# A change to a kernel

A Trainium2 kernel in raw Bass for eight cores. Each change is traced through the code before it is run; then its result is given, and at the end why.

## The inputs

From the reference program:

~~~python
D_MODEL = 1024
BATCH = 1
SEQ = 1024
DEPTH = 1
FOURIER_GROUPS = 8
FOURIER_GROUP_DIM = 128
FOURIER_WIDTH = FOURIER_GROUPS * FOURIER_GROUP_DIM
ATTN_HEAD_DIM = 64
N_HEADS = D_MODEL // (2 * ATTN_HEAD_DIM)
QK_WIDTH = N_HEADS * 2 * ATTN_HEAD_DIM
V_WIDTH = N_HEADS * 2 * ATTN_HEAD_DIM
IN_WIDTH = FOURIER_WIDTH + 2 * QK_WIDTH + V_WIDTH
N_BRANCHES = 2
D_FF = ((-(-8 * D_MODEL // 3) + 255) // 256) * 256
PLE_DIM = 256
Q_BLOCK = 128
RMS_EPS = 1e-6
kernel_name = "hybrid_fnet_diffattn_encoder_block"
_drawn_inputs = setup_inputs
def setup_inputs(seed: int = 0) -> dict:
    key = jax.random.key(seed)
    ks = jax.random.split(key, 24)
    f32 = jnp.float32
    def w(k, shape, fan_in):
        return jax.random.normal(k, shape, f32) * (fan_in ** -0.5)
    def gain(k, shape):
        return 1.0 + 0.02 * jax.random.normal(k, shape, f32)
    L = DEPTH
    return {
        "x": jax.random.normal(ks[0], (BATCH, SEQ, D_MODEL), f32),
        "p": jax.random.normal(ks[1], (DEPTH, BATCH, SEQ, PLE_DIM), f32),
        "g_mix": gain(ks[2], (L, D_MODEL)),
        "w_in": w(ks[3], (L, D_MODEL, IN_WIDTH), D_MODEL),
        "lambda_q1": 0.1 * jax.random.normal(ks[4], (L, ATTN_HEAD_DIM), f32),
        "lambda_k1": 0.1 * jax.random.normal(ks[5], (L, ATTN_HEAD_DIM), f32),
        "lambda_q2": 0.1 * jax.random.normal(ks[6], (L, ATTN_HEAD_DIM), f32),
        "lambda_k2": 0.1 * jax.random.normal(ks[7], (L, ATTN_HEAD_DIM), f32),
        "g_subln": gain(ks[8], (L, 2 * ATTN_HEAD_DIM)),
        "w_fourier_out": w(ks[9], (L, FOURIER_WIDTH, D_MODEL), FOURIER_WIDTH),
        "w_attn_out": w(ks[10], (L, V_WIDTH, D_MODEL), V_WIDTH),
        "w_branch_gate": w(ks[11], (L, D_MODEL, N_BRANCHES * D_MODEL), D_MODEL),
        "b_branch_gate": 0.02 * jax.random.normal(ks[12], (L, N_BRANCHES * D_MODEL), f32),
        "w_o": w(ks[13], (L, D_MODEL, D_MODEL), D_MODEL),
        "g_ffn": gain(ks[14], (L, D_MODEL)),
        "w_ffn_gate": w(ks[15], (L, D_MODEL, D_FF), D_MODEL),
        "w_ffn_up": w(ks[16], (L, D_MODEL, D_FF), D_MODEL),
        "w_ffn_down": w(ks[17], (L, D_FF, D_MODEL), D_FF),
        "g_ple": gain(ks[18], (L, D_MODEL)),
        "w_ple_gate": w(ks[19], (L, D_MODEL, D_MODEL), D_MODEL),
        "w_ple_proj": w(ks[20], (L, PLE_DIM, D_MODEL), PLE_DIM),
        "g_final": gain(ks[21], (D_MODEL,)),
    }
def setup_inputs(seed=0):
    import zlib
    import numpy as np
    out = dict(_drawn_inputs(seed))
    spreads = {}
    factors = {'g_mix': 3.477,
     'lambda_k1': 4.497,
     'lambda_q2': 4.742,
     'g_subln': 6.993,
     'b_branch_gate': 8.0,
     'g_ffn': 4.655,
     'g_ple': 8.0,
     'g_final': 2.75}
    for name, (base, spread) in spreads.items():
        noise = np.random.default_rng([zlib.crc32(name.encode()), seed]).standard_normal(out[name].shape)
        drawn = base * np.exp(spread * noise) if base else spread * noise
        out[name] = __import__('jax').numpy.asarray(drawn.astype(out[name].dtype))
    for name, factor in factors.items():
        out[name] = (out[name] * factor).astype(out[name].dtype)
    return out
~~~

## The kernel

This version passes the check below. Parts that the changes do not touch are left out, as marked.

~~~python
from contextlib import ExitStack
import concourse.bass as bass
from concourse import mybir
F32 = mybir.dt.float32
F32R = mybir.dt.float32r
ALU = mybir.AluOpType
ACT = mybir.ActivationFunctionType
CORES = 8
P = 128
SEQ = 1024
D = 1024
KT = D // P
TT = SEQ // P
HALF = 512
MIRROR = P // 2
GROUPS = 8
HEADS = 8
HD = 64
PAIRS = HEADS // 2
# ... lines 20 to 23 left out
NJ = -(-D_FF // HALF)
FF_WIDTH = [min(HALF, D_FF - HALF * j) for j in range(NJ)]
CHUNK = 1024
# ... lines 27 to 34 left out
    return 4 if kind in "VAO" else 2
def step_weights(s):
    kind, c = s[:2]
# ... lines 38 to 50 left out
    elif kind in ("FG", "FU"):
        chunks = column_chunks({"FG": "w_ffn_gate", "FU": "w_ffn_up"}[kind], HALF * c, FF_WIDTH[c])
    elif kind in COLUMNS:
# ... lines 54 to 59 left out
COLUMNS = {"Q": ("w_in", D), "U": ("w_in", 0), "G": ("w_branch_gate", 0), "F": ("w_fourier_out", 0),
           "A": ("w_attn_out", 0), "O": ("w_o", 0), "PG": ("w_ple_gate", 0)}
# ... lines 62 to 74 stand in the diff
        if p == 0:
            out += [("T", a, 0), ("S", b), ("T", a, 1)] + unit("G", 2)
# ... lines 77 to 93 left out
SCHEDULE = schedule()
STEP = {s: i for i, s in enumerate(SCHEDULE)}
STREAM, USER = [], []
FIRST, COUNT = {}, {}
# ... lines 98 to 102 left out
STREAM_AT = {j: n for n, j in enumerate(j for j in range(N_CHUNKS) if STREAM[j][0] != "x")}
MERGES = {("A", 0, 3): 0, ("A", 1, 3): 1}
# ... lines 105 to 112 stand in the diff
    _t = _s if _s[0] in "KV" else _s[:2]
    if _s[0] in "KV" or _s[0] in "QUGFO" and _s[2] == 0:
        TURN[_t] = len(TURN)
        TURN_BANK[_t] = 6 + TURN[_t] % 2
TURN_FREE = {t: max([0] + [TURN[o] + 1 for o in TURN if TURN[o] < TURN[t] and TURN_BANK[o] == TURN_BANK[t]]) for t in TURN}
# ... lines 118 to 123 stand in the diff
    done, count = {}, 0
# ... lines 125 to 131 left out
        done[s] = count
# ... lines 133 to 157 left out
        at = min(free, key=lambda a: free[a][0])
# ... lines 159 to 161 left out
LAST_S, LAST_V = ("S", HEADS - 1), ("V", PAIRS - 1, 3)
HI_POOL = [(64 + 4 * r, None, None) for r in range(HI_SLOTS)]
# ... lines 164 to 166 left out
HI_HOME = homes(HI_POOL, range(N_CHUNKS))
RAW_HOME = homes(RAW_POOL, [j for j in range(N_CHUNKS) if USER[j][0] != "PS"])
# ... lines 169 to 179 left out
def tiles(ap):
    return ap.rearrange("p (f c) -> p f c", c=P)
def encoder_layer(nc, x, xt, p, stream, cols_in, consts_in, g_mix, b_branch_gate, g_ffn, g_ple, g_final,
                  chan_in, pos_in, distance_in, out):
    ctx = ExitStack()
    with ctx:
        arena_bytes = 212736
        ctx.enter_context(nc.sbuf_tensor("arena", [P, arena_bytes // 4], F32))
        base = 16512
        def place(name, at, shape, dt=F32):
            size = 4
            for n in shape[1:]:
                size *= n
            assert at % 32 == 0 and at + size <= arena_bytes, (name, at, size)
            return nc.alloc_sbuf_tensor_at(name, shape, dt, offset=base + at)
        def sem(name):
            return ctx.enter_context(nc.semaphore(name))
        K = 1024
        h_hi = place("h_hi", 0, [P, TT, KT, P], F32R)
        h_lo = place("h_lo", 32 * K, [P, TT, KT, P], F32R)
        w_hi_buf = {at: place(f"w_hi{at}", at * K, [P, CHUNK], F32R) for at, _, _ in HI_POOL}
        w_raw = {at: place(f"w_raw{at}", at * K, [P, CHUNK]) for at, _, _ in RAW_POOL}
        w_lo_buf = {at: place(f"w_lo{at}", at * K, [P, CHUNK], F32R) for at, _, _ in RAW_POOL}
        xt_tiles = [place(f"xt_tile{k}", (144 + 4 * k) * K, [P, SEQ]) for k in range(KT)]
# ... lines 204 to 210 stand in the diff
        pos_raw = place("pos_raw", 192 * K, [P, SUMS, P])
        pos_lo = place("pos_lo", 192 * K, [P, SUMS, P], F32R)
        pos_hi = place("pos_hi", 196 * K, [P, SUMS, P], F32R)
        q_nat = place("q_nat", 196 * K, [P, D])
        gain_mix = place("gain_mix", 176 * K, [P, D])
        rstd_row = place("rstd_row", 188 * K, [P, SEQ])
        at_hi = place("at_hi", 160 * K, [P, KT, P], F32R)
# ... lines 218 to 235 stand in the diff
        gate_a = place("gate_a", 196 * K, [P, D])
# ... lines 237 to 240 left out
        v2 = place("v2", 144 * K, [P, TT, 2, 2 * P], F32R)
        probs = [place(f"probs{c}", (160 + 4 * c) * K, [P, SEQ]) for c in range(2)]
        wt_hi = place("wt_hi", 168 * K, [P, TT, P], F32R)
        wt_lo = place("wt_lo", 172 * K, [P, TT, P], F32R)
        distance = place("distance", 176 * K, [P, SEQ])
# ... lines 246 to 255 stand in the diff
        def column(name, n):
# ... lines 257 to 272 stand in the diff
        gain_final = place("gain_final", 140 * K, [P, D])
# ... lines 274 to 298 left out
        banks = ctx.enter_context(nc.psum_tensor("banks", [P, 8, HALF], F32))
        def bank(i, lo=0, hi=HALF):
            return banks[:, i, lo:hi]
        def half(n):
            return slice(n * HALF, (n + 1) * HALF)
        own = (slice(0, HD), slice(HD, P))
        x_in = [sem(f"x_in{t}") for t in range(TT)]
        xt_in = [sem(f"xt_in{k}") for k in range(KT)]
        gain_in, col_in, consts_ld, pos_ld = sem("gain_in"), sem("col_in"), sem("consts_ld"), sem("pos_ld")
        distance_ld, chan_ld, late_in = sem("distance_ld"), sem("chan_ld"), sem("late_in")
        bias_in = [sem(f"bias_in{n}") for n in range(2)]
        raw_in = {at: sem(f"raw_in{at}") for at in w_raw}
        w_hi, w_lo, chunk_done = sem("w_hi"), sem("w_lo"), sem("chunk_done")
# ... lines 312 to 318 stand in the diff
        k_scaleds, k_his, k_los, v_his = sem("k_scaleds"), sem("k_his"), sem("k_los"), sem("v_his")
        q_tp, q_his, q_los = sem("q_tp"), sem("q_his"), sem("q_los")
        lam_dots, lam_exped, lam_ready, sub_ready = sem("lam_dots"), sem("lam_exped"), sem("lam_ready"), sem("sub_ready")
        score_done, biased, max_ready, exped = sem("score_done"), sem("biased"), sem("max_ready"), sem("exped")
        inv_done, coef_done, diff_done = sem("inv_done"), sem("coef_done"), sem("diff_done")
        t_done, t_his, t_los = sem("t_done"), sem("t_his"), sem("t_los")
# ... lines 325 to 333 stand in the diff
        x_added, r_sq, r_summed, r_inv = sem("x_added"), sem("r_sq"), sem("r_summed"), sem("r_inv")
        silu_done, gu_done, d_half = sem("silu_done"), sem("gu_done"), sem("d_half")
        ple_sig, ple_mul, x3_done, x3g_done = sem("ple_sig"), sem("ple_mul"), sem("x3_done"), sem("x3g_done")
        y_done = [sem(f"y_done{n}") for n in range(2)]
        out_stored = sem("out_stored")
        block = ctx.enter_context(nc.Block())
        def ge(eng, s, value):
            if value > 0:
                eng.wait_ge(s, value)
        def product_done(s):
            kind, c = s[:2]
            if kind == "K":
                return k_done, 2 * c + s[2] + 1
            if kind == "V":
                return v_done, 4 * c + s[2] + 1
            if s == ("D", NJ - 1, 0):
                return d_half, 1
            return chunk_done, USED[s]
# ... lines 352 to 356 left out
        def turn_bank(s):
            return bank(TURN_BANK[turn_of(s)])
# ... lines 359 to 379 left out
        def _(sp):
# ... lines 381 to 387 left out
            def load_late():
# ... lines 389 to 391 left out
                sp.dma_start(p_raw[:], p).then_inc(late_in, 16)
                sp.dma_start(gain_ple[:], g_ple).then_inc(late_in, 16)
                sp.dma_start(gain_final[:], g_final).then_inc(late_in, 16)
            def load_channels():
# ... lines 396 to 402 stand in the diff
            keys0, keys1, values = FIRST["K", 0, 0], FIRST["K", 1, 0], FIRST["V", 0, 0]
# ... lines 404 to 411 left out
            for t in X_ORDER:
                if t != HALVES:
                    sp.wait_ge(n_lo, (x_home[t] - 144) // 4 + 1)
                sp.dma_start(x_tiles[t][:], x[t]).then_inc(x_in[t], 16)
# ... lines 416 to 422 stand in the diff
                load_chunk(j)
# ... lines 424 to 430 left out
        def _(pool):
            shifts = [0]
            def inverse_rms(rstd, mean, eps, done):
                n = shifts[0] = shifts[0] + 1
                nc.gpsimd.tensor_tensor(shifted[:, n - 1:n], mean, eps, ALU.add).then_inc(shift_done, 1)
# ... lines 436 to 451 stand in the diff
                kind, c = s[:2]
# ... lines 453 to 469 left out
        def _(act):
            made = [0]
            def chunk_hi(j):
                at, _, event = HI_HOME[j]
# ... lines 474 to 482 stand in the diff
                    nc.scalar.copy(w_hi_buf[at][:], x_tiles[c - 1][:]).then_inc(w_hi, 1)
# ... lines 484 to 486 left out
            def his_until(n):
                for j in range(made[0], n):
                    chunk_hi(j)
                made[0] = max(made[0], n)
# ... lines 491 to 504 stand in the diff
                                     scale=gain_col[:, k:k + 1]).then_inc(n_hi, 1)
            def keys_hi(s):
                c, part = s[1], half(s[2])
# ... lines 508 to 511 left out
            for k in range(KT):
                turned_hi(k)
# ... lines 514 to 555 stand in the diff
                        act.wait_ge(max_ready, 2 * c + i + 1)
                        nc.scalar.activation(probs[i][:], probs[i][:], ACT.Exp, bias=neg_max[:, col],
                                             scale=2.0 ** -(c + 1), accum_out=exp_sum[:, col]).then_inc(exped, 1)
# ... lines 559 to 569 left out
                elif kind == "AT":
                    act.wait_ge(at_done, c + 1)
# ... lines 572 to 589 stand in the diff
                    nc.scalar.activation(gate, gate, ACT.Sigmoid).then_inc(sig_done, 1)
# ... lines 591 to 622 left out
        def _(dve):
            made = [0]
            def lo_part(dst, src, hi):
                return nc.vector.tensor_tensor(dst, src, hi.bitcast(F32), ALU.subtract)
            def chunk_lo(j):
# ... lines 628 to 635 stand in the diff
                else:
                    at = RAW_HOME[j][0]
                    lo_part(w_lo_buf[at][:], w_raw[at][:], hi).then_inc(w_lo, 1)
            def los_until(n):
                for j in range(made[0], n):
# ... lines 641 to 650 stand in the diff
                                               gain_col[:, k:k + 1], h_hi[:, :, k, :].bitcast(F32),
                                               ALU.mult, ALU.subtract).then_inc(n_lo, 1)
            def keys_scaled(s):
                c, part = s[1], half(s[2])
# ... lines 655 to 664 left out
                    tiles(q_nat[:, half(c)]), tiles(turn_bank(("Q", c))), x_rstd[:, 0:1],
# ... lines 666 to 673 left out
            for k in range(KT):
                turned_lo(k)
# ... lines 676 to 691 stand in the diff
                dve.wait_ge(exped, 2 * h + 2)
# ... lines 693 to 696 left out
                    .then_inc(coef_done, 1)
# ... lines 698 to 725 stand in the diff
                    for n in range(2):
                        nc.vector.tensor_tensor(a_nat[:, half(n)], bank(4 + n), gain_mix[:, half(n)], ALU.mult)\
# ... lines 728 to 747 stand in the diff
                                                       ALU.add, ALU.subtract).then_inc(lam_ready, 1)
# ... lines 749 to 779 left out
                elif kind == "G" and s[2] == 1:
# ... lines 781 to 783 left out
                    nc.vector.scalar_tensor_tensor(gate, turn_bank(("G", c)), x_rstd[:, 0:1], gate,
                                                   ALU.mult, ALU.add).then_inc(turn_read, 1)
# ... lines 786 to 795 stand in the diff
                        part = (slice(None), slice(4 * n, 4 * n + 4), slice(None))
                        lo_part(ft_lo[part], tiles(bank(n)), ft_hi[part]).then_inc(ft_lod, 1)
# ... lines 798 to 855 left out
        def _(pe):
            def passes(out_ap, a_hi, a_lo, b_hi, b_lo, first, last):
                for q, (a, b) in enumerate(((a_hi, b_hi), (a_hi, b_lo), (a_lo, b_hi))):
                    ins = nc.tensor.matmul(out_ap, a, b, start=first and q == 0, stop=last and q == 2)
                return ins
# ... lines 861 to 890 left out
            def first_keys():
# ... lines 892 to 894 left out
                for k in range(KT):
                    pe.wait_ge(n_hi, k + 1)
                    for part, rows in ((0, h_hi), (1, h_hi), (0, h_lo)):
                        if part == 0 and rows is h_lo:
                            pe.wait_ge(n_lo, k + 1)
                        for s in FIRST_KEYS:
# ... lines 901 to 903 left out
                            ins = nc.tensor.matmul(tiles(turn_bank(s)), weights[c][part][:, k, :],
                                                   rows[:, 4 * n:4 * n + 4, k, :], start=k == 0 and part == 0 and rows is h_hi,
                                                   stop=k == KT - 1 and rows is h_lo)
# ... lines 907 to 928 stand in the diff
                if s in FIRST_KEYS:
                    continue
                if turn_of(s) is not None:
                    turn_starts(s)
# ... lines 933 to 939 stand in the diff
                    parts = [chunk(FIRST[kind, c, 0] + q, 2 * P) for q in range(2)]
                    for i in range(2):
                        t = 2 * s[2] + i
                        for k in range(KT):
                            hi, lo = parts[k // 4]
# ... lines 945 to 960 left out
                elif kind == "UT":
                    pe.wait_ge(turn_read, TURN["U", c] + 1)
                    transposes(2 + c, u_nat[:, half(c)], 4, ut_done)
# ... lines 964 to 977 stand in the diff
                    columns(s, turn_bank(("F", c)), ft_hi, ft_lo)
# ... lines 979 to 985 stand in the diff
# ... lines 986 to 1096 left out
def shape_constants(c):
    import numpy as np
# ... lines 1099 to 1119 stand in the diff
    import numpy as _np
# ... lines 1121 to 1124 left out
    for j, at in STREAM_AT.items():
        name, k, n, c0, width = STREAM[j]
        part = _np.asarray(inputs[name])[0, k * P:(k + n) * P, c0:c0 + width]
        stream[at] = part.reshape(n, P, width).transpose(1, 0, 2).reshape(P, CHUNK)
    x, p = _np.asarray(inputs["x"])[0], _np.asarray(inputs["p"])[0, 0]
    def rows(a):
        a = _np.asarray(a).reshape(1, -1)
        return _np.broadcast_to(a, (P, a.shape[1]))
    shared = {f"in_{n}_dram": _np.ascontiguousarray(rows(inputs[n])) for n in ROWS}
    g_cols = _np.asarray(inputs["g_mix"]).reshape(KT, P).T
    lams = [rows(inputs[f"lambda_{n}"]) for n in ("q1", "k1", "q2", "k2")]
# ... lines 1136 to 1143 stand in the diff
                     "in_cols_dram": _np.ascontiguousarray(cols), "in_consts_dram": _np.ascontiguousarray(consts),
# ... lines 1145 to 1155 left out
~~~

## The check

Each version is built for the chip and then run in the instruction-level simulator with its race detector on. The run must end, and the outputs must be finite and agree with the reference within bounds. A version can fail by a data race, a semaphore race, a deadlock, NaN or inf, wrong values, a read of memory that it has not written, or a refusal by the build. The simulator fills memory that was never written with NaN and refuses most reads of bytes that still belong to an earlier tile.

## Change 1, to the kernel above

~~~diff
--- before.py
+++ after.py
@@ -62,13 +62,14 @@
 FIRST_KEYS = [("K", c, n) for c in range(2) for n in range(2)]
 HALVES = TT // 2
 SUMS = HALVES + 1
+SQUARES_DVE = (HALVES - 2, HALVES - 1)
 X_ORDER = [t for n in range(HALVES) for t in (HALVES + n, n)]
 def schedule():
     def unit(kind, c):
         return [(kind, c, n) for n in range(parts(kind))]
-    out = FIRST_KEYS + [("V", 0, 0), ("V", 0, 1), ("PS", 0), ("RT", 0)] + [("PS", t) for t in range(1, SUMS)]
-    out += [("V", 0, 2), ("AT", 0), ("AT", 1)] + unit("Q", 0) + unit("U", 0) + unit("Q", 1) + [("QT", 0)]
-    out += unit("U", 1) + [("QT", 1), ("UT", 0)] + unit("G", 0) + [("UT", 1)] + unit("G", 1)
+    out = FIRST_KEYS + [("V", 0, 0), ("V", 0, 1), ("PS", 0), ("PS", 1), ("PS", 2), ("RT", 0), ("PS", 3), ("RT", 1), ("PS", 4)]
+    out += [("Q", 0, 0), ("AT", 0), ("Q", 0, 1), ("AT", 1)] + unit("U", 0) + unit("Q", 1) + [("QT", 0)]
+    out += unit("U", 1) + [("QT", 1), ("UT", 0)] + unit("G", 0) + [("UT", 1), ("V", 0, 2)] + unit("G", 1)
     out += [("CH", 0), ("V", 0, 3), ("S", 0)] + unit("F", 0) + unit("F", 1)
     for p in range(PAIRS):
         a, b = 2 * p, 2 * p + 1
@@ -105,8 +106,9 @@
 MAKES_CHUNKS = {_s: _after[0][-1] != "T" and _after[0] not in ("CH", "OS", "ON")
                 and _after not in MERGES and _second not in MERGES
                 for _s, _after, _second in zip(SCHEDULE, SCHEDULE[1:] + [("end",)], SCHEDULE[2:] + [("end",)] * 2)}
-TURN = {s: n for n, s in enumerate([("V", 0, 0), ("V", 0, 1)] + FIRST_KEYS)}
-TURN_BANK = dict(zip(TURN, (0, 1, 6, 7, 2, 3)))
+KEYS_OF_HALF = [[("K", c, n) for c in range(2)] for n in range(2)]
+TURN = {s: n for n, s in enumerate([("V", 0, 0), ("V", 0, 1)] + KEYS_OF_HALF[0] + KEYS_OF_HALF[1])}
+TURN_BANK = dict(zip(TURN, (0, 1, 6, 2, 7, 3)))
 for _s in SCHEDULE:
     if _s in TURN:
         continue
@@ -118,6 +120,7 @@
 GATES = {("G", 1, 0): 0, ("V", 0, 3): 1, ("A", 1, 1): 2, ("G", 3, 1): 3}
 T_AT = {s: n for n, s in enumerate(s for s in SCHEDULE if s[0] == "T")}
 K_AT = {s: n for n, s in enumerate(s for s in TURN if s[0] == "K")}
+SQ_AT = {t: n for on in (False, True) for n, t in enumerate(t for t in X_ORDER if (t in SQUARES_DVE) == on)}
 ST_AT = {s: n for n, s in enumerate(s for s in SCHEDULE if s[0] in ("oT", "mT", "x1T", "pT", "gT", "x2T"))}
 ST_BANK = {"oT": (2, 3), "mT": (2, 3), "x1T": (0, 1), "pT": (4,), "gT": (6, 7) * 3, "x2T": (6, 7)}
 def used_up():
@@ -204,7 +207,6 @@
         x_home = {HALVES: 180, **{t: 160 + 4 * t for t in range(HALVES)},
                   **{HALVES + t: 144 + 4 * t for t in range(1, HALVES)}}
         x_tiles = [place(f"x_tile{t}", x_home[t] * K, [P, D]) for t in range(TT)]
-        x_signed = [place("x_signed0", 144 * K, [P, D])] + x_tiles[HALVES + 1:]
         xs_of = [HALVES] + list(range(HALVES))
         xs_lo = [place(f"xs_lo{c}", x_home[t] * K, [P, D], F32R) for c, t in enumerate(xs_of)]
         x_squares = [place(f"x_squares{r}", (128 + 4 * r) * K, [P, D]) for r in range(4)]
@@ -218,18 +220,13 @@
         at_lo = place("at_lo", 164 * K, [P, KT, P], F32R)
         a_nat = place("a_nat", 172 * K, [P, D])
         u_nat = place("u_nat", 168 * K, [P, D])
-        ut = place("ut", 172 * K, [P, GROUPS, P])
-        b1_hi = place("b1_hi", 160 * K, [P, GROUPS, P], F32R)
-        b2_hi = place("b2_hi", 164 * K, [P, GROUPS, P], F32R)
-        b1 = place("b1", 176 * K, [P, GROUPS, P])
-        b1_lo = place("b1_lo", 176 * K, [P, GROUPS, P], F32R)
-        b2 = place("b2", 196 * K, [P, GROUPS, P])
-        b2_lo = place("b2_lo", 196 * K, [P, GROUPS, P], F32R)
-        mixed = place("mixed", 168 * K, [P, GROUPS, MIRROR])
-        kept = place("kept", 170 * K, [P, GROUPS, MIRROR])
-        chan_raw = place("chan_raw", 192 * K, [P, 2, P])
-        chan_lo = place("chan_lo", 192 * K, [P, 2, P], F32R)
-        chan_hi = place("chan_hi", 193 * K, [P, 2, P], F32R)
+        cos_hi = place("cos_hi", 160 * K, [P, GROUPS, 2, MIRROR], F32R)
+        cos_lo = place("cos_lo", 172 * K, [P, GROUPS, 2, MIRROR], F32R)
+        sin_hi = place("sin_hi", 164 * K, [P, GROUPS, MIRROR], F32R)
+        sin_lo = place("sin_lo", 166 * K, [P, GROUPS, MIRROR], F32R)
+        chan_raw = place("chan_raw", 192 * K, [P, 3, P])
+        chan_lo = place("chan_lo", 192 * K, [P, 3, P], F32R)
+        chan_hi = place("chan_hi", 194 * K, [P, 3, P], F32R)
         ft_hi = place("ft_hi", 168 * K, [P, KT, P], F32R)
         ft_lo = place("ft_lo", 172 * K, [P, KT, P], F32R)
         gate_f = place("gate_f", 200 * K, [P, D])
@@ -246,10 +243,9 @@
         q_hi = place("q_hi", 180 * K, [P, HEADS, P], F32R)
         q_lo = place("q_lo", 184 * K, [P, HEADS, P], F32R)
         o_nat = place("o_nat", 200 * K, [P, D])
-        consts = place("consts", 204 * K, [P, 2 * P + 4 * HD + MIRROR])
+        consts = place("consts", 204 * K, [P, 2 * P + 4 * HD])
         ident, sub_gain = consts[:, 0:P], consts[:, P:2 * P]
         lam_rows = [consts[:, 2 * P + HD * r:2 * P + HD * (r + 1)] for r in range(4)]
-        mask = consts[:, 2 * P + 4 * HD:2 * P + 4 * HD + MIRROR]
         o_part = place("o_part", 205 * K, [P, P])
         o_sum = place("o_sum", 205 * K + 512, [P, P])
         used = [206 * K + 256]
@@ -257,16 +253,20 @@
             used[0] += 32 * (-(-n // 8))
             return place(name, used[0] - 32 * (-(-n // 8)), [P, n])
         x_mean, x_rstd, x_sign = column("x_mean", TT), column("x_rstd", TT), column("x_sign", HALVES)
-        cols = column("cols", KT + HEADS + HALVES)
+        x_ratio, slots, slot_part = column("x_ratio", HALVES), column("slots", 2 * GROUPS), column("slot_part", GROUPS)
+        cols = column("cols", KT + HEADS + HALVES + 2)
         gain_col, q_scale = cols[:, 0:KT], cols[:, KT:KT + HEADS]
         sign_in = cols[:, KT + HEADS:KT + HEADS + HALVES]
+        paired = cols[:, KT + HEADS + HALVES:KT + HEADS + HALVES + 1]
+        single = cols[:, KT + HEADS + HALVES + 1:KT + HEADS + HALVES + 2]
         row_max, neg_max, exp_sum = column("row_max", 16), column("neg_max", 16), column("exp_sum", 16)
         inv_sum, coef, o_eps = column("inv_sum", HEADS), column("coef", HEADS), column("o_eps", HEADS)
         o_mean, o_rstd = column("o_mean", HEADS), column("o_rstd", HEADS)
         lam_exp, lam_dot, neg_lam = column("lam_exp", 2), column("lam_dot", 2), column("neg_lam", 1)
         r_mean, r_rstd = column("r_mean", 4), column("r_rstd", 4)
         r_sum, shifted = column("r_sum", 1), column("shifted", TT + HEADS + 3)
-        neg_half, eps_col = column("neg_half", 1), column("eps_col", 1)
+        neg_half, eps_col, half_col = column("neg_half", 1), column("eps_col", 1), column("half_col", 1)
+        x_root = column("x_root", HALVES)
         x_own = place("x_own", 128 * K, [P, D])
         gain_ffn = place("gain_ffn", 132 * K, [P, D])
         gain_ple = place("gain_ple", 136 * K, [P, D])
@@ -312,7 +312,7 @@
         x_sq, x_inv = sem("x_sq"), sem("x_inv")
         pool_ready, shift_done = sem("pool_ready"), sem("shift_done")
         n_hi, n_lo, rstd_turned, rstd_ready = sem("n_hi"), sem("n_lo"), sem("rstd_turned"), sem("rstd_ready")
-        signed, x_signs, combed = sem("signed"), sem("x_signs"), sem("combed")
+        x_roots, x_sqd, x_signs, x_ratios, combed = sem("x_roots"), sem("x_sqd"), sem("x_signs"), sem("x_ratios"), sem("combed")
         pos_hid, pos_lod = sem("pos_hid"), sem("pos_lod")
         a_done, a_copied = sem("a_done"), sem("a_copied")
         k_done, v_done, turn_read = sem("k_done"), sem("v_done"), sem("turn_read")
@@ -325,9 +325,9 @@
         pv_done, o_parted, o_summed = sem("pv_done"), sem("o_parted"), sem("o_summed")
         o_sq, o_inv, o_done = sem("o_sq"), sem("o_inv"), sem("o_done")
         at_done, at_hid, at_lod = sem("at_done"), sem("at_hid"), sem("at_lod")
-        chan_hid, chan_lod, ut_done, ut_copied = sem("chan_hid"), sem("chan_lod"), sem("ut_done"), sem("ut_copied")
-        fold_step, b_done, b_hid = sem("fold_step"), sem("b_done"), sem("b_hid")
-        b1_lod, b2_lod = sem("b1_lod"), sem("b2_lod")
+        chan_hid, chan_lod, ut_done = sem("chan_hid"), sem("chan_lod"), sem("ut_done")
+        ut_hid, ut_lod, slot_step = sem("ut_hid"), sem("ut_lod"), sem("slot_step")
+        slot_done, slot_hid, slot_lod = sem("slot_done"), sem("slot_hid"), sem("slot_lod")
         ch_done, ft_hid, ft_lod = sem("ch_done"), sem("ft_hid"), sem("ft_lod")
         st_done, st_his, st_los = sem("st_done"), sem("st_his"), sem("st_los")
         sig_done, gated, m_done, xg_done = sem("sig_done"), sem("gated"), sem("m_done"), sem("xg_done")
@@ -396,7 +396,8 @@
                 sp.wait_ge(a_done, SUMS + 1)
                 sp.dma_start(chan_raw[:], chan_in).then_inc(chan_ld, 16)
             def load_distance():
-                sp.wait_ge(ch_done, 2)
+                sp.wait_ge(a_copied, 2)
+                sp.wait_ge(q_tp, 2)
                 sp.dma_start(distance[:], distance_in).then_inc(distance_ld, 16)
                 load_bias(1, gate_a)
             sp.dma_start(cols[:], cols_in).then_inc(col_in, 16)
@@ -416,7 +417,7 @@
                 if t == HALVES:
                     sp.dma_start(consts[:], consts_in).then_inc(consts_ld, 16)
             sp.dma_start(gain_mix[:], g_mix).then_inc(gain_in, 16)
-            early = [(STEP["PS", SUMS - 1], load_channels), (STEP["CH", 0], load_distance), (STEP[LAST_S], load_late)]
+            early = [(STEP["PS", SUMS - 1], load_channels), (STEP["QT", 1], load_distance), (STEP[LAST_S], load_late)]
             for n, j in enumerate(sorted(set(RAW_HOME) - {keys0, keys1, values, values + 1})):
                 while early and RAW_HOME[j][1] >= early[0][0]:
                     early.pop(0)[1]()
@@ -436,16 +437,23 @@
                 pool.wait_ge(shift_done, n)
                 nc.gpsimd.tensor_tensor(rstd, shifted[:, n - 1:n], neg_half[:], ALU.pow).then_inc(done, 1)
             nc.gpsimd.memset(neg_half[:], -0.5).then_inc(pool_ready, 1)
+            nc.gpsimd.memset(half_col[:], 0.5).then_inc(pool_ready, 1)
             nc.gpsimd.memset(eps_col[:], EPS).then_inc(pool_ready, 1)
-            pool.wait_ge(pool_ready, 2)
+            pool.wait_ge(pool_ready, 3)
             pool.wait_ge(col_in, 16)
             for n, t in enumerate(X_ORDER):
-                pool.wait_ge(x_sq, n + 1)
+                pool.wait_ge(x_sqd if t in SQUARES_DVE else x_sq, SQ_AT[t] + 1)
                 inverse_rms(x_rstd[:, t:t + 1], x_mean[:, t:t + 1], eps_col[:], x_inv)
                 if t >= HALVES:
                     pool.wait_ge(x_inv, n + 1)
                     nc.gpsimd.tensor_tensor(x_sign[:, t - HALVES:t - HALVES + 1], x_rstd[:, t:t + 1],
                                             sign_in[:, t - HALVES:t - HALVES + 1], ALU.mult).then_inc(x_signs, 1)
+                else:
+                    nc.gpsimd.tensor_tensor(x_root[:, t:t + 1], shifted[:, n:n + 1], half_col[:], ALU.pow).then_inc(x_roots, 1)
+                    pool.wait_ge(x_signs, t + 1)
+                    pool.wait_ge(x_roots, t + 1)
+                    nc.gpsimd.tensor_tensor(x_ratio[:, t:t + 1], x_sign[:, t:t + 1], x_root[:, t:t + 1], ALU.mult)\
+                        .then_inc(x_ratios, 1)
             pool.wait_ge(consts_ld, 16)
             nc.gpsimd.tensor_scalar(sub_gain, sub_gain, 1.0 - LAMBDA_INIT, None, ALU.mult).then_inc(sub_ready, 1)
             for s in SCHEDULE:
@@ -474,9 +482,8 @@
                 if event:
                     act.wait_ge(signal[event[0]], event[1])
                 if USER[j] == ("PS", 0):
-                    act.wait_ge(x_inv, 1)
-                    nc.scalar.activation(w_hi_buf[at][:], x_tiles[HALVES][:], ACT.Copy,
-                                         scale=x_rstd[:, HALVES:HALVES + 1]).then_inc(w_hi, 1)
+                    act.wait_ge(x_in[HALVES], 16)
+                    nc.scalar.copy(w_hi_buf[at][:], x_tiles[HALVES][:]).then_inc(w_hi, 1)
                 elif USER[j][0] == "PS":
                     c = USER[j][1]
                     act.wait_ge(combed, c)
@@ -491,14 +498,26 @@
             def square(src, dst, mean, done, width=D):
                 nc.scalar.activation(dst, src, ACT.Square, scale=width ** -0.5, accum_out=mean).then_inc(done, 1)
             def square_x(t):
-                n = X_ORDER.index(t)
+                n = SQ_AT[t]
                 ge(act, x_sq, n - 3)
                 act.wait_ge(x_in[t], 16)
                 square(x_tiles[t][:], x_squares[n % 4][:], x_mean[:, t:t + 1], x_sq)
-            def sign_x(t):
-                act.wait_ge(x_signs, t + 1)
-                nc.scalar.activation(x_signed[t][:], x_tiles[HALVES + t][:], ACT.Copy, scale=x_sign[:, t:t + 1])\
-                    .then_inc(signed, 1)
+            def position_hi(c):
+                t = xs_of[c]
+                act.wait_ge(pos_ld, 16)
+                act.wait_ge(x_inv, X_ORDER.index(t) + 1)
+                nc.scalar.activation(pos_hi[:, c, :], pos_raw[:, c, :], ACT.Copy, scale=x_rstd[:, t:t + 1])\
+                    .then_inc(pos_hid, 1)
+            def values_hi(s):
+                act.wait_ge(*product_done(s))
+                if s[1] == 0 and s[2]:
+                    act.wait_ge(combed, s[2] + 1)
+                ge(act, pv_done, 2 * s[1])
+                for i in range(2):
+                    t = 2 * s[2] + i
+                    ins = nc.scalar.activation(v2[:, t, 0, :], turn_bank(s)[:, 2 * P * i:2 * P * (i + 1)],
+                                               ACT.Copy, scale=x_rstd[:, t:t + 1])
+                ins.then_inc(v_his, 1)
             def turned_hi(k):
                 act.wait_ge(xt_in[k], 16)
                 nc.scalar.activation(h_hi[:, :, k, :], xt_tiles[k][:].rearrange("p (t n) -> p t n", n=P), ACT.Copy,
@@ -514,42 +533,38 @@
                 if k == 0:
                     his_until(2)
             his_until(4)
-            act.wait_ge(pos_ld, 16)
-            nc.scalar.copy(pos_hi[:], pos_raw[:]).then_inc(pos_hid, 1)
-            for t in range(HALVES):
-                square_x(HALVES + t)
-                square_x(t)
-                if t == 0:
-                    his_until(5)
-                    act.wait_ge(n_lo, 1)
-                sign_x(t)
-                if t:
-                    his_until(5 + t)
-            his_until(5 + HALVES)
+            square_x(4)
+            his_until(5)
+            square_x(0)
+            square_x(5)
+            position_hi(0)
+            square_x(1)
+            his_until(6)
+            position_hi(1)
+            square_x(6)
+            his_until(7)
+            position_hi(2)
+            square_x(7)
+            values_hi(("V", 0, 0))
+            his_until(8)
+            position_hi(3)
+            his_until(9)
+            position_hi(4)
             for s in SCHEDULE:
                 kind, c = s[:2]
                 if kind == "K" and c >= 2:
                     keys_hi(s)
                 elif kind == "RT":
-                    for n in range(2):
-                        act.wait_ge(rstd_turned, n + 1)
-                        nc.scalar.copy(rstd_row[:, half(n)], bank(n)).then_inc(rstd_ready, 1)
-                    for keys in FIRST_KEYS:
+                    act.wait_ge(rstd_turned, c + 1)
+                    nc.scalar.copy(rstd_row[:, half(c)], bank(c)).then_inc(rstd_ready, 1)
+                    for keys in KEYS_OF_HALF[c]:
                         keys_hi(keys)
                 elif kind == "QT":
                     act.wait_ge(q_tp, c + 1)
                     heads = slice(4 * c, 4 * c + 4)
                     nc.scalar.copy(q_hi[:, heads, :], tiles(bank(4 + c))).then_inc(q_his, 1)
-                elif kind == "V":
-                    act.wait_ge(*product_done(s))
-                    if c == 0:
-                        act.wait_ge(combed, s[2] + 1)
-                    ge(act, pv_done, 2 * c)
-                    for i in range(2):
-                        t = 2 * s[2] + i
-                        ins = nc.scalar.activation(v2[:, t, 0, :], turn_bank(s)[:, 2 * P * i:2 * P * (i + 1)],
-                                                   ACT.Copy, scale=x_rstd[:, t:t + 1])
-                    ins.then_inc(v_his, 1)
+                elif kind == "V" and s != ("V", 0, 0):
+                    values_hi(s)
                 elif kind == "S":
                     for i in range(2):
                         col = slice(2 * c + i, 2 * c + i + 1)
@@ -572,18 +587,22 @@
                     nc.scalar.copy(at_hi[:, 4 * c:4 * c + 4, :], tiles(bank(c))).then_inc(at_hid, 1)
                 elif kind == "UT":
                     act.wait_ge(ut_done, c + 1)
-                    nc.scalar.copy(ut[:, 4 * c:4 * c + 4, :], tiles(bank(2 + c))).then_inc(ut_copied, 1)
+                    waves = tiles(bank(2 + c))
+                    part = slice(4 * c, 4 * c + 4)
+                    nc.scalar.copy(cos_hi[:, part, :, :],
+                                   waves[:, :, 0:MIRROR].unsqueeze(2).broadcast_to([P, 4, 2, MIRROR])).then_inc(ut_hid, 1)
+                    nc.scalar.copy(sin_hi[:, part, :], waves[:, :, MIRROR:P]).then_inc(ut_hid, 1)
                     if c == 1:
                         act.wait_ge(chan_ld, 16)
                         nc.scalar.copy(chan_hi[:], chan_raw[:]).then_inc(chan_hid, 1)
+                        act.wait_ge(slot_done, 2)
+                        act.wait_ge(ut_lod, 4)
+                        nc.scalar.copy(cos_hi[:, :, 1, 0:1], slots[:, 0:GROUPS].unsqueeze(2)).then_inc(slot_hid, 1)
+                        nc.scalar.copy(sin_hi[:, :, 0:1], slots[:, GROUPS:].unsqueeze(2)).then_inc(slot_hid, 1)
                 elif kind == "CH":
                     for n in range(2):
                         act.wait_ge(ch_done, n + 1)
                         nc.scalar.copy(ft_hi[:, 4 * n:4 * n + 4, :], tiles(bank(n))).then_inc(ft_hid, 1)
-                elif s == ("G", 1, 0):
-                    for n, (src, dst) in enumerate(((b1, b1_hi), (b2, b2_hi))):
-                        act.wait_ge(b_done, n + 1)
-                        nc.scalar.copy(dst[:], src[:]).then_inc(b_hid, 1)
                 if s in GATES:
                     act.wait_ge(turn_read, TURN["G", GATES[s]] + 1)
                     gate = gates[GATES[s] // 2][:, half(GATES[s] % 2)]
@@ -628,8 +647,7 @@
                 hi = w_hi_buf[HI_HOME[j][0]][:]
                 dve.wait_ge(w_hi, j + 1)
                 if USER[j] == ("PS", 0):
-                    nc.vector.scalar_tensor_tensor(xs_lo[0][:], x_tiles[HALVES][:], x_rstd[:, HALVES:HALVES + 1],
-                                                   hi.bitcast(F32), ALU.mult, ALU.subtract).then_inc(w_lo, 1)
+                    lo_part(xs_lo[0][:], x_tiles[HALVES][:], hi).then_inc(w_lo, 1)
                 elif USER[j][0] == "PS":
                     c = USER[j][1]
                     lo_part(xs_lo[c][:], x_tiles[c - 1][:], hi).then_inc(w_lo, 1)
@@ -641,10 +659,28 @@
                     chunk_lo(j)
                 made[0] = max(made[0], n)
             def comb(t):
-                dve.wait_ge(signed, t + 1)
-                dve.wait_ge(x_inv, 2 * t + 2)
-                nc.vector.scalar_tensor_tensor(x_tiles[t][:], x_tiles[t][:], x_rstd[:, t:t + 1], x_signed[t][:],
+                dve.wait_ge(x_ratios, t + 1)
+                if t in SQUARES_DVE:
+                    dve.wait_ge(x_sqd, SQ_AT[t] + 1)
+                nc.vector.scalar_tensor_tensor(x_tiles[t][:], x_tiles[HALVES + t][:], x_ratio[:, t:t + 1], x_tiles[t][:],
                                                ALU.mult, ALU.add).then_inc(combed, 1)
+            def square_x(t):
+                dve.wait_ge(x_in[t], 16)
+                nc.vector.tensor_tensor_reduce(x_squares[2 + SQ_AT[t]][:], x_tiles[t][:], x_tiles[t][:], 1.0 / D, 0.0,
+                                               ALU.mult, ALU.add, x_mean[:, t:t + 1]).then_inc(x_sqd, 1)
+            def position_lo(c):
+                t = xs_of[c]
+                dve.wait_ge(pos_hid, c + 1)
+                nc.vector.scalar_tensor_tensor(pos_lo[:, c, :], pos_raw[:, c, :], x_rstd[:, t:t + 1],
+                                               pos_hi[:, c, :].bitcast(F32), ALU.mult, ALU.subtract).then_inc(pos_lod, 1)
+            def values_lo(s):
+                dve.wait_ge(v_his, 4 * s[1] + s[2] + 1)
+                for i in range(2):
+                    t = 2 * s[2] + i
+                    ins = nc.vector.scalar_tensor_tensor(
+                        v2[:, t, 1, :], turn_bank(s)[:, 2 * P * i:2 * P * (i + 1)], x_rstd[:, t:t + 1],
+                        v2[:, t, 0, :].bitcast(F32), ALU.mult, ALU.subtract)
+                ins.then_inc(turn_read, 1)
             def turned_lo(k):
                 dve.wait_ge(n_hi, k + 1)
                 nc.vector.scalar_tensor_tensor(h_lo[:, :, k, :], xt_tiles[k][:].rearrange("p (t n) -> p t n", n=P),
@@ -676,16 +712,27 @@
                 if k == 0:
                     los_until(2)
             los_until(4)
-            dve.wait_ge(pos_hid, 1)
-            lo_part(pos_lo[:], pos_raw[:], pos_hi[:]).then_inc(pos_lod, 1)
             dve.wait_ge(consts_ld, 16)
             for r in range(2):
                 nc.vector.tensor_tensor_reduce(lam_rows[2 * r], lam_rows[2 * r], lam_rows[2 * r + 1], 1.0, 0.0,
                                                ALU.mult, ALU.add, lam_dot[:, r:r + 1]).then_inc(lam_dots, 1)
-            for t in range(HALVES):
-                comb(t)
-                los_until(5 + t)
-            los_until(5 + HALVES)
+            comb(0)
+            los_until(5)
+            position_lo(0)
+            los_until(6)
+            comb(1)
+            position_lo(1)
+            square_x(2)
+            los_until(7)
+            comb(2)
+            position_lo(2)
+            square_x(3)
+            values_lo(("V", 0, 0))
+            los_until(8)
+            comb(3)
+            position_lo(3)
+            los_until(9)
+            position_lo(4)
             def diff(h):
                 sum0, sum1 = exp_sum[:, 2 * h:2 * h + 1], exp_sum[:, 2 * h + 1:2 * h + 2]
                 col = slice(h, h + 1)
@@ -698,28 +745,32 @@
                 dve.wait_ge(coef_done, h + 1)
                 nc.vector.scalar_tensor_tensor(probs[0][:], probs[1][:], coef[:, col], probs[0][:],
                                                ALU.mult, ALU.add).then_inc(diff_done, 1)
-            def fold():
-                cos, sin = ut[:, :, 0:MIRROR], ut[:, :, MIRROR:P]
-                m = mask.unsqueeze(1).broadcast_to([P, GROUPS, MIRROR])
-                nc.vector.tensor_tensor(b2[:, :, MIRROR:P], sin, m, ALU.mult).then_inc(fold_step, 1)
-                nc.vector.tensor_tensor(mixed[:], cos, m, ALU.mult).then_inc(fold_step, 1)
-                nc.vector.tensor_copy(b1[:, :, 0:MIRROR], cos)
-                dve.wait_ge(fold_step, 2)
-                nc.vector.tensor_tensor(kept[:], sin, b2[:, :, MIRROR:P], ALU.subtract).then_inc(fold_step, 1)
-                dve.wait_ge(fold_step, 3)
-                nc.vector.tensor_tensor(b1[:, :, MIRROR:P], mixed[:], kept[:], ALU.add).then_inc(b_done, 1)
-                nc.vector.tensor_scalar(b2[:, :, 0:MIRROR], b2[:, :, MIRROR:P], -1.0, None, ALU.mult)\
-                    .then_inc(b_done, 1)
+            def slot_values():
+                first = banks[:, 2:4, :].rearrange("p b (f c) -> p b f c", c=P)
+                cos, sin = first[:, :, :, 0], first[:, :, :, MIRROR]
+                def pairs(ap):
+                    return ap.rearrange("p (b f) -> p b f", b=2)
+                nc.vector.tensor_scalar(pairs(slot_part[:]), cos, paired, None, ALU.mult).then_inc(slot_step, 1)
+                nc.vector.tensor_scalar(pairs(slots[:, GROUPS:]), sin, paired, None, ALU.mult).then_inc(slot_done, 1)
+                dve.wait_ge(slot_step, 1)
+                nc.vector.scalar_tensor_tensor(pairs(slots[:, 0:GROUPS]), sin, single, pairs(slot_part[:]),
+                                               ALU.mult, ALU.add).then_inc(slot_done, 1)
+            def slot_lows():
+                dve.wait_ge(slot_hid, 2)
+                dve.wait_ge(ut_lod, 4)
+                for lo, hi, part in ((cos_lo[:, :, 1, 0:1], cos_hi[:, :, 1, 0:1], slots[:, 0:GROUPS]),
+                                     (sin_lo[:, :, 0:1], sin_hi[:, :, 0:1], slots[:, GROUPS:])):
+                    lo_part(lo, part.unsqueeze(2), hi).then_inc(slot_lod, 1)
             for s in SCHEDULE:
                 kind, c = s[:2]
                 if kind == "K" and c >= 2:
                     keys_scaled(s)
                 elif kind == "RT":
-                    dve.wait_ge(rstd_ready, 2)
-                    for keys in FIRST_KEYS:
+                    dve.wait_ge(rstd_ready, c + 1)
+                    for keys in KEYS_OF_HALF[c]:
                         keys_scaled(keys)
                 elif s == ("PS", SUMS - 1):
-                    for keys in FIRST_KEYS:
+                    for keys in KEYS_OF_HALF[0] + KEYS_OF_HALF[1]:
                         keys_lo(keys)
                     dve.wait_ge(gain_in, 16)
                     dve.wait_ge(a_done, SUMS + 1)
@@ -728,20 +779,10 @@
                             .then_inc(a_copied, 1)
                 elif kind == "Q" and s[2] == 1:
                     queries(c)
-                elif s == ("G", 1, 0):
-                    for n, (src, hi, lo, done) in enumerate(((b1, b1_hi, b1_lo, b1_lod), (b2, b2_hi, b2_lo, b2_lod))):
-                        dve.wait_ge(b_hid, n + 1)
-                        lo_part(lo[:], src[:], hi[:]).then_inc(done, 1)
                 elif kind == "QT":
                     query_los(c)
-                elif kind == "V":
-                    dve.wait_ge(v_his, 4 * c + s[2] + 1)
-                    for i in range(2):
-                        t = 2 * s[2] + i
-                        ins = nc.vector.scalar_tensor_tensor(
-                            v2[:, t, 1, :], turn_bank(s)[:, 2 * P * i:2 * P * (i + 1)], x_rstd[:, t:t + 1],
-                            v2[:, t, 0, :].bitcast(F32), ALU.mult, ALU.subtract)
-                    ins.then_inc(turn_read, 1)
+                elif kind == "V" and s != ("V", 0, 0):
+                    values_lo(s)
                     if s == ("V", 0, 3):
                         dve.wait_ge(lam_exped, 1)
                         nc.vector.scalar_tensor_tensor(neg_lam[:], lam_exp[:, 1:2], -LAMBDA_INIT, lam_exp[:, 0:1],
@@ -786,10 +827,19 @@
                 elif kind == "U" and s[2] == 1:
                     dve.wait_ge(*product_done(s))
                     nc.vector.tensor_copy(u_nat[:, half(c)], turn_bank(("U", c))).then_inc(turn_read, 1)
-                elif kind == "UT" and c == 1:
-                    dve.wait_ge(ut_copied, 2)
-                    dve.wait_ge(chan_ld, 16)
-                    fold()
+                elif kind == "UT":
+                    waves = tiles(bank(2 + c))
+                    part = slice(4 * c, 4 * c + 4)
+                    if c == 1:
+                        dve.wait_ge(ut_done, 2)
+                        slot_values()
+                    dve.wait_ge(ut_hid, 2 * c + 1)
+                    lo_part(cos_lo[:, part, :, :], waves[:, :, 0:MIRROR].unsqueeze(2).broadcast_to([P, 4, 2, MIRROR]),
+                            cos_hi[:, part, :, :]).then_inc(ut_lod, 1)
+                    dve.wait_ge(ut_hid, 2 * c + 2)
+                    lo_part(sin_lo[:, part, :], waves[:, :, MIRROR:P], sin_hi[:, part, :]).then_inc(ut_lod, 1)
+                    if c == 1:
+                        slot_lows()
                 elif kind == "CH":
                     for n in range(2):
                         dve.wait_ge(ft_hid, n + 1)
@@ -907,22 +957,21 @@
                             if k == KT - 1 and rows is h_lo:
                                 ins.then_inc(k_done, 1)
             def position_sums(t):
-                pe.wait_ge(pos_lod, 1)
+                pe.wait_ge(pos_lod, t + 1)
                 hi, lo = chunk(FIRST["PS", t], D)
                 for n in range(2):
                     ins = passes(bank(4 + n), pos_hi[:, t, :], pos_lo[:, t, :], hi[:, 0, half(n)], lo[:, 0, half(n)],
                                  t == 0, t == SUMS - 1)
                     if t == SUMS - 1 or n == 1:
                         ins.then_inc(a_done, 1)
-            def rstd_turns():
+            def rstd_turns(n):
                 pe.wait_ge(consts_ld, 16)
                 pe.wait_ge(x_inv, TT)
-                pe.wait_ge(turn_read, 2)
-                for t in range(TT):
-                    ins = nc.tensor.transpose(bank(t // 4, t % 4 * P, (t % 4 + 1) * P),
+                pe.wait_ge(turn_read, n + 1)
+                for t in range(4 * n, 4 * n + 4):
+                    ins = nc.tensor.transpose(bank(n, t % 4 * P, (t % 4 + 1) * P),
                                               x_rstd[:, t:t + 1].broadcast_to([P, P]), ident)
-                    if t % 4 == 3:
-                        ins.then_inc(rstd_turned, 1)
+                ins.then_inc(rstd_turned, 1)
             first_keys()
             for s in SCHEDULE:
                 kind, c = s[:2]
@@ -933,7 +982,7 @@
                 if kind == "K":
                     keys(s)
                 elif kind == "RT":
-                    rstd_turns()
+                    rstd_turns(c)
                 elif kind == "PS":
                     position_sums(c)
                 elif kind == "V":
@@ -964,14 +1013,16 @@
                 elif kind == "G":
                     columns(s, turn_bank(("G", c)), own_hi, own_lo)
                 elif kind == "CH":
-                    pe.wait_ge(b1_lod, 1)
-                    pe.wait_ge(b2_lod, 1)
+                    pe.wait_ge(slot_lod, 2)
                     pe.wait_ge(chan_lod, 1)
                     for n in range(2):
                         groups = slice(4 * n, 4 * n + 4)
-                        for trig, (hi, lo) in enumerate(((b1_hi, b1_lo), (b2_hi, b2_lo))):
-                            ins = passes(tiles(bank(n)), chan_hi[:, trig, :], chan_lo[:, trig, :], hi[:, groups, :],
-                                         lo[:, groups, :], trig == 0, trig == 1)
+                        sums = tiles(bank(n))
+                        passes(bank(n).rearrange("p (f s c) -> p f s c", s=2, c=MIRROR), chan_hi[:, 0, :], chan_lo[:, 0, :],
+                               cos_hi[:, groups, :, :], cos_lo[:, groups, :, :], True, False)
+                        for side in range(2):
+                            ins = passes(sums[:, :, side * MIRROR:(side + 1) * MIRROR], chan_hi[:, 1 + side, :],
+                                         chan_lo[:, 1 + side, :], sin_hi[:, groups, :], sin_lo[:, groups, :], False, True)
                         ins.then_inc(ch_done, 1)
                 elif kind == "F":
                     pe.wait_ge(ft_lod, 2)
@@ -979,7 +1030,7 @@
                 elif kind == "S":
                     if c == 0:
                         pe.wait_ge(ft_lod, 2)
-                        pe.wait_ge(ut_copied, 2)
+                        pe.wait_ge(slot_lod, 2)
                         pe.wait_ge(q_los, 2)
                     ge(pe, biased, 2 * c)
                     pe.wait_ge(k_los, K_AT["K", c, 1] + 1)
@@ -1099,21 +1150,21 @@
     mine, order = np.array(core_tokens(c)), np.array(token_order(c))
     row = np.arange(P)
     turn = 2 * np.pi * (np.outer(row, row) % P) / P
-    chan = np.stack([np.cos(turn), np.sin(turn)], 1) / np.sqrt(P)
+    chan = np.stack([np.cos(turn), -np.sin(turn), np.sin(turn)], 1) / np.sqrt(P)
     lone = np.array([(n + SEQ // 2) % SEQ in set(core_tokens(c)) for n in mine])
     sign = np.full((P, HALVES), -1.0 if mine[0] % 2 else 1.0)
     sign[lone, 0] = 0
     counted = np.concatenate([order[SEQ // 2:SEQ // 2 + P], order[:SEQ // 2]])
     turn = 2 * np.pi * (np.outer(counted, mine) % SEQ) / SEQ
     pos = np.concatenate([np.cos(turn[:, :MIRROR]), np.sin(turn[:, :MIRROR])], 1)
-    mask = np.ones((P, MIRROR))
+    paired = np.ones((P, 1))
     if c == 0:
         pos[:, MIRROR] = np.cos(turn[:, MIRROR])
-        mask[:, 0] = 0
+        paired[:] = 0
     pos[:P][~lone] = 0
     pos = (pos / np.sqrt(SEQ)).reshape(SUMS, P, P).transpose(1, 0, 2)
     q_scale = HD ** -0.5 * 2.0 ** np.arange(1, HEADS + 1)
-    out = {"ident": np.eye(P), "mask": mask, "sign": sign, "q_scale": np.repeat(q_scale[None], P, 0), "chan": chan,
+    out = {"ident": np.eye(P), "paired": paired, "sign": sign, "q_scale": np.repeat(q_scale[None], P, 0), "chan": chan,
            "pos": pos, "distance": -np.abs(mine[:, None] - order[None, :])}
     return {k: np.ascontiguousarray(v, dtype=np.float32) for k, v in out.items()}
 def kernel(**inputs):
@@ -1136,8 +1187,8 @@
     maps = []
     for c in range(CORES):
         fixed = shape_constants(c)
-        cols = _np.concatenate([g_cols, fixed["q_scale"], fixed["sign"]], 1)
-        consts = _np.concatenate([fixed["ident"], rows(inputs["g_subln"]), *lams, fixed["mask"]], 1)
+        cols = _np.concatenate([g_cols, fixed["q_scale"], fixed["sign"], fixed["paired"], 1 - fixed["paired"]], 1)
+        consts = _np.concatenate([fixed["ident"], rows(inputs["g_subln"]), *lams], 1)
         maps.append({"in_x_dram": _np.ascontiguousarray(x[token_order(c)].reshape(TT, P, D)),
                      "in_xt_dram": _np.ascontiguousarray(x[token_order(c)].T.reshape(KT, P, SEQ)),
                      "in_p_dram": _np.ascontiguousarray(p[core_tokens(c)]), "in_stream_dram": stream,
~~~

### Trace

1. The hunks, in order.
- Schedule: RT splits into RT0 and RT1, AT0/AT1 interleave with Q0, V(0,2) moves behind UT1.
- TURN and its banks become V00:0, V01:1, K00:6, K10:2, K01:7, K11:3. SQ_AT is new.
- Places: x_signed, ut, b1/b2, mixed and kept go. cos_hi 160K, sin_hi 164K, sin_lo 166K, cos_lo 172K and a three-matrix chan at 192K/194K come in.
- Columns: the mask leaves consts. x_ratio, slots, slot_part, half_col, x_root, paired and single are new.
- Semaphores: x_sqd, x_roots, x_ratios, ut_hid, ut_lod and slot_* are new.
- SP: load_distance fires at QT1. Pool: square roots and ratios.
- ACT/DVE: new prologue, per-column pos hi/lo, UT split, slot columns. PE: CH and RT rewritten. Host: chan, paired, consts.

2. Space for columns. The start is 206K+256 = 211200. x_mean, x_rstd and x_sign take 96; x_ratio, slots and slot_part 128; cols (22 floats) 96; three of 16 floats 192; five of HEADS 160; three lambda columns 96; r_mean and r_rstd 64; r_sum 32; shifted 96; three constants 96; x_root 32. The sum is 1088, so the end is 212288, below 212736. consts is now 512 floats and ends at 206K.

3. Squares. X_ORDER is 4,0,5,1,6,2,7,3. ACT squares 4,0,5,1,6,7, with SQ_AT 0..5 in that order; DVE squares 2,3 with 0,1. Pool at t=2 waits `x_sqd` 1, at t=7 `x_sq` 6, at t=3 `x_sqd` 2, and all are reachable. Scratch: DVE writes x_squares[2] and [3], which ACT used for t=5 and t=1. DVE passes comb(1) first, and `x_ratios` 2 follows Pool n=3, which waited `x_sq` 4. ACT n=4,5 use buffers 0,1 behind `ge(act, x_sq, n - 3)`.

4. Ratios. Pool reads `shifted[:, n:n+1]`, the element that inverse_rms wrote at that n and waited for by shift_done. For t=0 it waits x_signs 1 (from t=4) and x_roots 1; for t=3, 4 and 4. `pool_ready` 3 covers half_col. Mathematically x_t + x_{t+4}·sign·rstd_{t+4}/rstd_t, scaled by rstd_t in pos, gives the old comb. PS0 is raw x with pos scaled by rstd_4.

5. Prologue progress. ACT: his 6 needs combed 1, and DVE's comb(0) needs only x_sq 2, already issued by ACT. position_lo(1) needs ACT's position_hi(1), which needs x_inv 2. his 7 needs comb(1), before which DVE waits w_hi 6. values_hi(V00) needs PE's first keys and values, fed by los_until(4). his 8 needs comb(2), which sits before values_lo(V00) on DVE and needs DVE's own square_x(2). his 9 needs comb(3), whose preceding los_until(8) needs w_hi 8. No cycle.

6. Does comb(0) lose x_tile4? `los_until(5)` writes xs_lo[0] on the same 180K bytes that comb(0) reads, with no wait on combed in between. The write is by a later DVE instruction; the Trainium skill's PSUM page says the queue is strict FIFO, and its Vector page that the next op does not start until the pipe is empty. Its warning concerns read-after-write, and this is write-after-read. ACT's square of tile 4 finished before x_sq 1, which lies behind x_ratios 1. The order likely holds, with some doubt about the detector's strictness.

7. v2 against tiles. V00 writes 144K–148K, formerly xt_tile0. The removed `act.wait_ge(n_lo, 1)` is replaced by product_done(V00), since PE's first keys wait n_lo 8. V01 writes 148K–152K, x_tile5, after combed 2; V02 waits combed 3 and V03 combed 4. x_rstd 0 and 1 are covered by position_hi(2), which waited x_inv 4; 2 and 3 by position_hi(4), x_inv 8.

8. Turn order. turn_read increments follow V00, V01, then RT0's K00,K10, then RT1's K01,K11, which equals TURN. Q0 is turn 6 in bank 6 and waits 3; U0 is turn 7 in bank 7 and waits 5. Then Q1 8, U1 9, G0 10, V02 11, G1 12; DVE reads G0 at (G,0,1), before V02. k_done still counts K00,K01,K10,K11 in PE order, as product_done assumes. S0 waits K_AT[K01]+1 = 3. The bodies of keys_hi, keys_scaled and keys_lo are left out.

9. RT. `rstd_turns(n)` writes bank n after turn_read n+1, and V's ACT read precedes DVE's. AT later writes banks 0 and 1 behind a_copied, which DVE reaches after rstd_ready 2. Q0's open group sits in bank 6 while AT uses 0 and 1, so its flags survive.

10. Overlays in UT. cos_hi, sin_hi and sin_lo cover at_hi/at_lo; U1's matmuls precede UT0 on PE, so ut_done implies they ended. cos_lo replaces a_nat, already transposed. u_nat at 168K–172K is not overwritten by UT. ft_lo's first half, 172K–174K, equals cos_lo groups 0..3, free at ch_done 1; the second half waits for ft_hid 2. chan_hi ends at 195.5K, and load_channels waits a_done 6. The line that increments chan_lod is left out.

11. Distance. 176K held gain_mix, read before a_copied 2; gate_a at 196K held q_nat, read before q_tp 2. Both are waited. A raw chunk released at or after QT1 serves a later step, so SP's wait blocks nothing earlier.

12. Slot columns. ACT overwrites column 0 after `ut_lod` 4 and slot_done 2; DVE's slot_lows waits slot_hid 2 and ut_lod 4. slot_part is read after slot_step 1. Shapes: pairs [P,2,4] against first[...,0] [P,2,4]; lows are [P,8,1] on all three. Each operation has one PSUM input at most. Values: on core 0 paired=0, so the sine term is 0, side 1 column 0 is u[64], and side 0 column 0 is u[0]. Elsewhere paired=1 keeps both.

13. CH. The first pass starts the whole bank over [4,2,64] outputs; the sine passes add with start False onto each 64-column side. Side 0 uses -sin, side 1 +sin, matching the old b2. All its inputs come behind slot_lod 2 and chan_lod.

14. Bank sharing. Can ACT and DVE meet in one bank? At UT0, DVE starts cos_lo on bank 2 after ut_hid 1 while ACT's sin copy may still read bank 2. At UT1, slot_values reads bank 3 after ut_done 2, together with ACT's cos_hi copy. These are two reads. The Trainium skill's PSUM page says a read against a read on one bank and quadrant also raises a collision on the chip. The check runs in a simulator; whether its detector counts two reads is not shown. No write takes part: PE's next write there, S0, is behind slot_lod 2.

15. Weighing. No deadlock, stale read or wrong value was found. The riskiest new accesses are the two-engine reads of banks 2 and 3; no line separates them, and they fail only if the detector treats reads as conflicts. The write behind is closed by `pe.wait_ge(slot_lod, 2)`. Next is comb(0) before the in-place xs_lo[0], which rests on DVE queue order. The forecast is a pass, with a bank conflict as the main alternative.

Verdict before the run: it passes the check (chance of passing: 70 in 100).

### Result

The version failed with a data race.

~~~text
PsumBankConflict: PSUM bank conflict (core 0): DVE READ(banks) and the earlier Activation READ(banks) both use PSUM bank 2, partitions 0-31, and nothing orders them: the earlier instruction is Activation instruction #62 and engine DVE is only synchronized with Activation instructions through #61.
Prior Instruction I-813 : ACT TensorCopy out=[dt.float32r@sin_hi_126_set:[[512, 128], [1, 256]]] in=[dt.float32@banks_set+1088:[[4096, 128], [128, 4], [1, 64]]]  update:S[ut_hid]++1
Current Instruction I-1626 : DVE TensorTensor wait:S[ut_hid]>=1 out=[dt.float32r@cos_lo_125_set:[[1024, 128], [1, 512]]] in=[dt.float32@banks_set+1024:[[4096, 128], [128, 4], [0, 2], [1, 64]], dt.float32@cos_hi_124_set:[[1024, 128], [1, 512]]] op=AluOpType.subtract  update:S[ut_lod]++1
~~~

## Trying a fix

Step 14 found it: Activation #62, the `sin_hi` copy, still reads bank 2 when DVE's `cos_lo` subtraction passes `ut_hid` 1, which covers only #61. Its bank 3 case, `slot_values` behind `ut_done` 2, is the same slip. DVE must wait for both copies before any bank read.

~~~diff
--- before.py
+++ after.py
@@ -831,11 +831,10 @@
                     waves = tiles(bank(2 + c))
                     part = slice(4 * c, 4 * c + 4)
+                    dve.wait_ge(ut_hid, 2 * c + 2)
                     if c == 1:
                         dve.wait_ge(ut_done, 2)
                         slot_values()
-                    dve.wait_ge(ut_hid, 2 * c + 1)
                     lo_part(cos_lo[:, part, :, :], waves[:, :, 0:MIRROR].unsqueeze(2).broadcast_to([P, 4, 2, MIRROR]),
                             cos_hi[:, part, :, :]).then_inc(ut_lod, 1)
-                    dve.wait_ge(ut_hid, 2 * c + 2)
                     lo_part(sin_lo[:, part, :], waves[:, :, MIRROR:P], sin_hi[:, part, :]).then_inc(ut_lod, 1)
                     if c == 1:
~~~

Both Activation copies of a bank now complete before DVE reads it: `ut_hid` 2 for bank 2, `ut_hid` 4 for bank 3, the latter also ahead of `slot_values`. Activation issues both copies before it waits for `slot_done` or `ut_lod`, so no cycle arises, and no count or space changes. The remaining risk is a later fault that this message hid, in the slot columns, the channel matmuls or the moved loads; the traced orders there hold, so a pass is likely. Chance of passing: 83 in 100.

The patched version stopped with an error in the simulator.

~~~text
RuntimeError: I-2895: start=False matmul into banks outside an open accumulation group in that PSUM bank (none started, already stopped, or the data belongs to another group): missing start=True?
~~~

### A second try, on top of the first

The bank conflict no longer appears; the run now reaches a PE fault that likely sat behind it. The message names no source line, but the new CH code fits it. The cosine `passes` starts one group over all of `bank(n)`. The sine `passes` for side 0 then ends with `stop` True, which closes the group in that bank. Side 1 next issues its first matmul with `start` False into the same bank: already stopped. Both values of `n` have the slip. The old line used `trig == 1` and one stop. A repair has to give each side a started and a stopped group. Each side gets its own cosine and sine sums over the same columns, finished before the next starts.

~~~diff
--- before.py
+++ after.py
@@ -1018,9 +1018,10 @@
                         groups = slice(4 * n, 4 * n + 4)
                         sums = tiles(bank(n))
-                        passes(bank(n).rearrange("p (f s c) -> p f s c", s=2, c=MIRROR), chan_hi[:, 0, :], chan_lo[:, 0, :],
-                               cos_hi[:, groups, :, :], cos_lo[:, groups, :, :], True, False)
                         for side in range(2):
-                            ins = passes(sums[:, :, side * MIRROR:(side + 1) * MIRROR], chan_hi[:, 1 + side, :],
-                                         chan_lo[:, 1 + side, :], sin_hi[:, groups, :], sin_lo[:, groups, :], False, True)
+                            side_sums = sums[:, :, side * MIRROR:(side + 1) * MIRROR]
+                            passes(side_sums, chan_hi[:, 0, :], chan_lo[:, 0, :], cos_hi[:, groups, side, :],
+                                   cos_lo[:, groups, side, :], True, False)
+                            ins = passes(side_sums, chan_hi[:, 1 + side, :], chan_lo[:, 1 + side, :],
+                                         sin_hi[:, groups, :], sin_lo[:, groups, :], False, True)
                         ins.then_inc(ch_done, 1)
                 elif kind == "F":
~~~

Every side now runs six matmuls over identical columns with one start and one stop. Side 1's start clears the bank's written-bits, not its data, and side 0 accumulates nothing afterwards. `ins` remains the last matmul, so `ch_done` still counts 2. The columns summed and the operands are unchanged. Left are the chance that I-2895 comes from another place, and faults further on in the run; both weigh less than the plain double stop. Chance of passing: 85 in 100.

The patched version passed the check.

The pass confirms the first repair, and it places the second fault in the CH code; the patched version was not run on a chip. It does not show which condition of the second message applied: the regrouping removes side 0's early stop, and also the sine matmuls that added to half of a group started over the whole bank. The second try called the stop the fault and said that a repair has to give each side its own group. The first is likely and the second is not shown. The CH regrouping satisfies the simulator's group rule; it mends no fault that is shown to exist on a chip. The patch gives up DVE's overlap with ACT's copies in `UT` and the shared cosine pass, so each CH bank takes 12 matmuls instead of 9. `dve.wait_ge(ut_done, 2)` is now redundant.

## Why change 1 failed

Two reads of one PSUM bank and quadrant by different engines need an order, even on different columns. The message says so, and so does the Trainium skill's PSUM page, which measured ScalarE-read with VectorE-read raising the collision error on 20 of 20 executes, mostly with wrong data for the readers. Before the change only ACT read the `UT` banks, into `ut`, and DVE's `fold()` read SBUF after `ut_copied` 2.

The second fault is one of the simulator's bookkeeping: by its message, a matmul with `start` False here must not fall outside an open accumulation group in its bank. That side 0's `stop` had closed the group is the likely reading. The old `trig == 1` stopped only the last product. The same page finds that `last_mm` has no observable effect on a chip, so this slip alone would not have changed the sums there.

The trace in hindsight. Step 14 reached the exact pair and then let it go. It cited the page's rule that two reads collide, then left open whether the detector counts two reads, and step 15 forecast a pass on that. The check text names a data race among the failures without saying whether two reads count, but the page makes no exception for reads, so an unordered pair with no closing line should have carried the verdict. Its other place, `slot_values()` after `ut_done` 2, was a sound suspicion; the patched version orders it.

Step 13 followed the `start` flags of CH and left out the last argument of `passes`. Both sides passed True there, so the bank had one start and two stops.

Step 6 quoted the DVE drain without the page's caveat that an instruction which is not held starts earlier. Its conclusion about `comb(0)` and `xs_lo[0]` rests on that queue's order, and the patched version leaves those lines unchanged.

To carry over. When a change makes two engines access one PSUM bank and quadrant, check that a wait orders each access of one against each access of the other, in either direction. Two reads count as much as a read and a write, and different columns do not help. When it also splits an accumulation over parts of a bank, follow `stop` as well as `start`.
